# A change to a kernel

A Trainium2 kernel in raw Bass for eight cores. Each change is traced through the code before it is run; then its result is given, and at the end why.

## The reference

~~~python
import jax, jax.numpy as jnp
from jax import lax
import numpy as np
D_MODEL = 1024
BATCH = 8
SEQ = 2048
DEPTH = 1
D_MIX = D_MODEL
RET_WIDTH = D_MIX // 2
POOL_WIDTH = D_MIX - RET_WIDTH
RET_HEADS = 4
RET_HEAD_DIM = RET_WIDTH // RET_HEADS
RET_CHUNK = 128
ROPE_BASE = 10000.0
POOL_WINDOWS = (2, 4, 8, 16)
POOL_GROUPS = len(POOL_WINDOWS)
POOL_GROUP_DIM = POOL_WIDTH // POOL_GROUPS
IN_COLS = 4 * RET_WIDTH + POOL_WIDTH
N_GROUPS = 4
EXPERTS_PER_GROUP = 8
N_EXPERTS = N_GROUPS * EXPERTS_PER_GROUP
TOP_K_INNER = 2
D_EXPERT = 256
ALPHA = (2.0 * DEPTH) ** 0.25
BETA = (8.0 * DEPTH) ** -0.25
LN_EPS = 1e-5
kernel_name = "hymba_retention_pool_hiermoe_deepnorm_adaln"
def _layer_norm(x, w=None, b=None):
    xf = x.astype(jnp.float32)
    mu = jnp.mean(xf, axis=-1, keepdims=True)
    var = jnp.mean(jnp.square(xf - mu), axis=-1, keepdims=True)
    y = (xf - mu) * lax.rsqrt(var + LN_EPS)
    if w is not None:
        y = y * w.astype(jnp.float32) + b.astype(jnp.float32)
    return y.astype(x.dtype)
def _rotary(t, cos, sin):
    t1, t2 = jnp.split(t, 2, axis=-1)
    return jnp.concatenate([t1 * cos - t2 * sin, t1 * sin + t2 * cos], axis=-1)
def _retention(q, k, v):
    B, S, H, Dh = q.shape
    nc = S // RET_CHUNK
    lg = jnp.log1p(-jnp.exp2(-5.0 - jnp.arange(H, dtype=jnp.float32)))
    qc = q.reshape(B, nc, RET_CHUNK, H, Dh)
    kc = k.reshape(B, nc, RET_CHUNK, H, Dh)
    vc = v.reshape(B, nc, RET_CHUNK, H, Dh)
    i = jnp.arange(RET_CHUNK, dtype=jnp.float32)
    rel = i[:, None] - i[None, :]
    dmat = jnp.where(rel[None] >= 0, jnp.exp(jnp.maximum(rel, 0.0)[None] * lg[:, None, None]), 0.0)
    scores = jnp.einsum('bnchd,bnmhd->bnhcm', qc, kc) * dmat[None, None]
    intra = jnp.einsum('bnhcm,bnmhd->bnchd', scores, vc)
    k_decay = jnp.exp((RET_CHUNK - 1.0 - i)[None, :] * lg[:, None])
    kv = jnp.einsum('bnmhd,hm,bnmhe->nbhde', kc, k_decay, vc)
    chunk_decay = jnp.exp(RET_CHUNK * lg)[None, :, None, None]
    def step(state, kv_n):
        return state * chunk_decay + kv_n, state
    _, prev = lax.scan(step, jnp.zeros((B, H, Dh, Dh), jnp.float32), kv)
    q_decay = jnp.exp((i + 1.0)[:, None] * lg[None, :])
    cross = jnp.einsum('bnchd,nbhde,ch->bnche', qc, prev, q_decay)
    return (intra + cross).reshape(B, S, H, Dh)
def _multi_scale_pool(p):
    B, S, _ = p.shape
    pf = p.astype(jnp.float32)
    cs = jnp.concatenate([jnp.zeros((B, 1, POOL_WIDTH), jnp.float32), jnp.cumsum(pf, axis=1)], axis=1)
    t = jnp.arange(S)
    outs = []
    for g, w in enumerate(POOL_WINDOWS):
        lo_c, hi_c = g * POOL_GROUP_DIM, (g + 1) * POOL_GROUP_DIM
        csg = cs[:, :, lo_c:hi_c]
        upper = csg[:, 1:]
        lower = jnp.pad(csg[:, :S - w + 1], ((0, 0), (w - 1, 0), (0, 0)))
        count = jnp.minimum(t + 1, w).astype(jnp.float32)[None, :, None]
        outs.append((upper - lower) / count - pf[:, :, lo_c:hi_c])
    return jnp.stack(outs, axis=2)
def _hier_moe(u, w_group, b_group, w_router, b_router, w1, w3, w2):
    T = u.shape[0]
    gp = jax.nn.softmax((u @ w_group + b_group).astype(jnp.float32), axis=-1)
    g_prob, g_idx = lax.top_k(gp, 1)
    el = (u @ w_router + b_router).astype(jnp.float32).reshape(T, N_GROUPS, EXPERTS_PER_GROUP)
    sel = jnp.take_along_axis(el, g_idx[:, :, None], axis=1)[:, 0]
    top_v, top_i = lax.top_k(sel, TOP_K_INNER)
    cw = g_prob * jax.nn.softmax(top_v, axis=-1)
    within = jnp.einsum('tk,tke->te', cw, jax.nn.one_hot(top_i, EXPERTS_PER_GROUP, dtype=jnp.float32))
    gates = (jax.nn.one_hot(g_idx[:, 0], N_GROUPS, dtype=jnp.float32)[:, :, None] * within[:, None, :]).astype(u.dtype)
    y = jnp.zeros_like(u)
    for grp in range(N_GROUPS):
        h = jax.nn.silu(jnp.einsum('td,edf->tef', u, w1[grp])) * jnp.einsum('td,edf->tef', u, w3[grp])
        h = h * gates[:, grp, :, None]
        y = y + jnp.einsum('tef,efd->td', h, w2[grp])
    return y
def setup_inputs(seed: int = 0) -> dict:
    key = jax.random.key(seed)
    ks = jax.random.split(key, 24)
    D = D_MODEL
    nrm = jax.random.normal
    col_gain = jnp.concatenate([
        jnp.ones((2 * RET_WIDTH,), jnp.float32),
        jnp.full((RET_WIDTH,), BETA, jnp.float32),
        jnp.ones((RET_WIDTH,), jnp.float32),
        jnp.full((POOL_WIDTH,), BETA, jnp.float32),
    ])
    return {
        "x": nrm(ks[0], (BATCH, SEQ, D), jnp.float32),
        "c": nrm(ks[1], (BATCH, D), jnp.float32),
        "positions": jnp.broadcast_to(jnp.arange(SEQ, dtype=jnp.int32), (BATCH, SEQ)),
        "w_ada": nrm(ks[2], (DEPTH, D, 6 * D), jnp.float32) * D ** -0.5,
        "b_ada": 0.02 * nrm(ks[3], (DEPTH, 6 * D), jnp.float32),
        "w_in": nrm(ks[4], (DEPTH, D, IN_COLS), jnp.float32) * D ** -0.5 * col_gain,
        "ret_gn_w": 1.0 + 0.02 * nrm(ks[5], (DEPTH, RET_WIDTH), jnp.float32),
        "w_pool": nrm(ks[6], (DEPTH, POOL_GROUPS, POOL_GROUP_DIM, POOL_GROUP_DIM), jnp.float32) * POOL_GROUP_DIM ** -0.5,
        "pool_scale": 1.0 + 0.02 * nrm(ks[7], (DEPTH, POOL_WIDTH), jnp.float32),
        "w_out": nrm(ks[8], (DEPTH, D_MIX, D), jnp.float32) * D_MIX ** -0.5 * BETA,
        "ln1_w": 1.0 + 0.02 * nrm(ks[9], (DEPTH, D), jnp.float32),
        "ln1_b": 0.02 * nrm(ks[10], (DEPTH, D), jnp.float32),
        "w_group": nrm(ks[11], (DEPTH, D, N_GROUPS), jnp.float32) * D ** -0.5,
        "b_group": 0.01 * nrm(ks[12], (DEPTH, N_GROUPS), jnp.float32),
        "w_router": nrm(ks[13], (DEPTH, D, N_EXPERTS), jnp.float32) * D ** -0.5,
        "b_router": 0.01 * nrm(ks[14], (DEPTH, N_EXPERTS), jnp.float32),
        "w1": nrm(ks[15], (DEPTH, N_GROUPS, EXPERTS_PER_GROUP, D, D_EXPERT), jnp.float32) * D ** -0.5 * BETA,
        "w3": nrm(ks[16], (DEPTH, N_GROUPS, EXPERTS_PER_GROUP, D, D_EXPERT), jnp.float32) * D ** -0.5 * BETA,
        "w2": nrm(ks[17], (DEPTH, N_GROUPS, EXPERTS_PER_GROUP, D_EXPERT, D), jnp.float32) * D_EXPERT ** -0.5 * BETA,
        "ln2_w": 1.0 + 0.02 * nrm(ks[18], (DEPTH, D), jnp.float32),
        "ln2_b": 0.02 * nrm(ks[19], (DEPTH, D), jnp.float32),
    }
def reference(x, c, positions, w_ada, b_ada, w_in, ret_gn_w, w_pool, pool_scale, w_out,
              ln1_w, ln1_b, w_group, b_group, w_router, b_router, w1, w3, w2, ln2_w, ln2_b):
    B, S, D = x.shape
    inv_freq = ROPE_BASE ** (-jnp.arange(0, RET_HEAD_DIM, 2, dtype=jnp.float32) / RET_HEAD_DIM)
    ang = positions.astype(jnp.float32)[..., None] * inv_freq
    cos, sin = jnp.cos(ang)[:, :, None, :], jnp.sin(ang)[:, :, None, :]
    c_act = jax.nn.silu(c)
    for l in range(DEPTH):
        ada = (c_act @ w_ada[l] + b_ada[l])[:, None, :]
        shift1, scale1, gate1, shift2, scale2, gate2 = jnp.split(ada, 6, axis=-1)
        u = _layer_norm(x) * (1.0 + scale1) + shift1
        proj = u @ w_in[l]
        q, k, v, g, p = jnp.split(proj, [RET_WIDTH, 2 * RET_WIDTH, 3 * RET_WIDTH, 4 * RET_WIDTH], axis=-1)
        hs = (B, S, RET_HEADS, RET_HEAD_DIM)
        qr = _rotary(q.reshape(hs).astype(jnp.float32), cos, sin)
        kr = _rotary(k.reshape(hs).astype(jnp.float32), cos, sin) * RET_HEAD_DIM ** -0.5
        r = _retention(qr, kr, v.reshape(hs).astype(jnp.float32))
        r_mu = jnp.mean(r, axis=-1, keepdims=True)
        r_var = jnp.mean(jnp.square(r - r_mu), axis=-1, keepdims=True)
        r = ((r - r_mu) * lax.rsqrt(r_var + LN_EPS)).reshape(B, S, RET_WIDTH) * ret_gn_w[l]
        ret_out = jax.nn.silu(g) * r.astype(x.dtype)
        pooled = _multi_scale_pool(p).astype(x.dtype)
        pool_out = jnp.einsum('bsgc,gcd->bsgd', pooled, w_pool[l]).reshape(B, S, POOL_WIDTH) * pool_scale[l]
        mix = jnp.concatenate([ret_out, pool_out], axis=-1) @ w_out[l]
        x = _layer_norm(ALPHA * x + gate1 * mix, ln1_w[l], ln1_b[l])
        u2 = _layer_norm(x) * (1.0 + scale2) + shift2
        y = _hier_moe(u2.reshape(B * S, D), w_group[l], b_group[l], w_router[l], b_router[l],
                      w1[l], w3[l], w2[l]).reshape(B, S, D)
        x = _layer_norm(ALPHA * x + gate2 * y, ln2_w[l], ln2_b[l])
    return x
~~~

## The kernel

This version passes the check below. Parts that the changes do not touch are left out, as marked.

~~~python
import numpy as np
from contextlib import ExitStack
import concourse.bass as bass
import concourse.mybir as mybir
from concourse.bass_utils import run_bass_kernel_spmd
F32 = mybir.dt.float32
BF16 = mybir.dt.bfloat16
I32 = mybir.dt.int32
ALU = mybir.AluOpType
AF = mybir.ActivationFunctionType
AX = mybir.AxisListType
T = 2048
D = 1024
NT = 16
H = 4
NE = 32
ALPHA = 2.0 ** 0.25
LN_EPS = 1e-5
POOL_WINDOWS = (2, 4, 8, 16)
BIG = 1.0e9
TWO_PI = float(2.0 * np.pi)
CAP = 256
NOV = 15
NU = NE + NOV
NHI = 96
NSLOT = 7
NUG = 4
WORDER = (4, 1, 0, 2, 3)
ENGS = ("pe", "act", "dve", "pool", "sp")
GRAN = 16
DMA_SEMS = {"sp": 24, "pool": 24}
class Prog:
    def __init__(self):
        self.ops = []
        self.bulk = []
        self.reg = {}
        self.state = {}
        self.bounds = []
        self.regs = {}
    def region(self, name, off, n):
        self.reg[name] = (off, n)
    def _keys(self, name):
        r = self.reg.get(name)
        if r is None:
            return (name,)
        return range(r[0] // GRAN, (r[0] + r[1] + GRAN - 1) // GRAN)
    def _add(self, eng, fns, reads, writes, cost, mb, rank):
        if eng in ("act", "dve"):
            pr = [r for r in reads if r.startswith("pb")]
            reads = [r for r in reads if not r.startswith("pb")]
            writes = list(writes) + pr
        i = len(self.ops)
        preds = set()
        for name in reads:
            for k in self._keys(name):
                s = self.state.setdefault(k, [None, []])
                if s[0] is not None:
                    preds.add(s[0])
                s[1].append(i)
        for name in writes:
            for k in self._keys(name):
# ... lines 62 to 66 left out
        preds.discard(i)
        self.ops.append([eng, fns, preds, cost, mb, rank])
        return i
    def op(self, eng, fn, reads=(), writes=(), cost=0.3, rank=0.0):
        fns = fn if isinstance(fn, list) else [fn]
        return self._add(eng, fns, reads, writes, cost, None, rank)
    def dma(self, eng, fn, reads=(), writes=(), mb=0.5, cost=None, rank=0.0, chain=0, after=()):
        c = cost if cost is not None else (0.45 if eng == "sp" else 0.7)
        i = self._add(eng, [fn], reads, writes, c, mb, rank)
        self.ops[i][2].update(after)
        if chain:
            if len(self.bulk) >= chain:
                self.ops[i][2].add(self.bulk[-chain])
            self.bulk.append(i)
        return i
    def schedule(self):
        n = len(self.ops)
        succ = [[] for _ in range(n)]
        left = [0] * n
        for i, o in enumerate(self.ops):
            left[i] = len(o[2])
            for p in o[2]:
                succ[p].append(i)
        lat = {"pe": 0.45, "act": 0.2, "dve": 0.15, "pool": 0.25, "sp": 0.2}
        free = {e: 0.0 for e in ENGS}
        est = [0.0] * n
        ready = {e: [] for e in ENGS}
        for i in range(n):
            if not left[i]:
                ready[self.ops[i][0]].append(i)
        order = []
        self.starts = {}
# ... lines 99 to 136 left out
    def emit(self, nc, stack):
# ... lines 138 to 145 left out
        for i in order:
# ... lines 147 to 168 left out
            if mb is None:
                cnt[eng] += 1
                info[i] = (eng, cnt[eng], dict(sn), len(info))
                streams[eng].append((list(waits.items()), fns, eng))
            else:
                dval[key] = dval.get(key, 0) + 16
                info[i] = (key, dval[key], dict(sn), len(info))
                streams[eng].append((list(waits.items()), fns, key))
        sems = {}
        for e in ENGS:
            sems[e] = stack.enter_context(nc.semaphore("s_" + e))
        for key in dval:
            sems[key] = stack.enter_context(nc.semaphore("d_%s_%d" % (key[1], key[2])))
# ... lines 182 to 204 left out
def _consts():
# ... lines 206 to 220 left out
    amat = np.zeros((128, 3, 4, 128), np.float64)
    for g, w in enumerate(POOL_WINDOWS):
        for t in range(128):
            cnt0 = min(t + 1, w)
# ... lines 225 to 236 left out
    rcst[:, 160:192] = CAP * np.arange(32)[None, :]
    rcst[:, 192:224] = (CAP * (NE - 1) - CAP * np.arange(32))[None, :]
    rcst[:, 224:239] = np.arange(15)[None, :]
    rcst[:, 239] = m
# ... lines 241 to 249 left out
def c_act(n):
    return 0.2 + n * 0.00083
def c_dve(n):
    return 0.16 + n * 0.00105
def build_nc():
    consts, CD = _consts()
    nc = bass.Bass("TRN2", target_bir_lowering=False)
    def din(name, shape, dt=F32):
        return nc.dram_tensor(name, list(shape), dt, kind="ExternalInput").ap()
    x = din("x", [T, D])
    cols = din("cols", [128, 64])
    pos = din("pos", [1, T], I32)
    w_ada = din("w_ada", [128, 12 * 4096])
    w_in = din("w_in", [128, 5 * 4096])
    w_pool = din("w_pool", [128, 512])
    w_out = din("w_out", [128, 8192])
    ln1w = din("ln1w", [1, D]); ln1b = din("ln1b", [1, D])
    ln2w = din("ln2w", [1, D]); ln2b = din("ln2b", [1, D])
    wr = din("wr", [128, 288]); br = din("br", [1, 36])
    w123 = din("w123", [NE * 128, 6144])
    c_rt = din("rcst", [128, 256]); c_tri = din("tri", [128, 128])
    c_ident = din("ident", [128, 128]); c_perm = din("perm", [128, 128])
    c_mask = din("mask", [128, 512]); c_small = din("small", [128, 16]); c_amat = din("amat", [128, 1536])
    out = nc.dram_tensor("out", [T, D], F32, kind="ExternalOutput").ap()
    u2d = nc.dram_tensor("u2d", [T, D], BF16, kind="Internal").ap()
    ytok = nc.dram_tensor("ytok", [2 * T, D], F32, kind="Internal").ap()
    P = Prog()
    P.bounds += [("bw", NE * 128 - 1), ("bt", T - 1), ("by", 2 * T - 1)]
    X, CAT, WO, S0 = 0, 16384, 24576, 28672
    st = ExitStack()
    with st:
        M = st.enter_context(nc.sbuf_tensor("M", [128, 50648], F32))
        RC = st.enter_context(nc.sbuf_tensor("RC", [128, 1536], F32))
        G2 = st.enter_context(nc.sbuf_tensor("G2", [128, 1024], F32))
        pps = [st.enter_context(nc.psum_tensor("pp%d" % i, [128, 1024], F32)) for i in range(4)]
        def pb(i):
            return pps[i // 2][:, (i % 2) * 512:(i % 2 + 1) * 512]
        def pbb(i):
            return pb(i).bitcast(BF16)
        def pp(i):
            return pps[i][:, :]
        def B(names, off, ncol, dt=F32, pat=None, **kw):
            for nm in (names if isinstance(names, (list, tuple)) else [names]):
                P.region(nm, off, ncol)
            v = M[:, off:off + ncol]
            if dt != F32:
                v = v.bitcast(dt)
            if pat:
                v = v.rearrange(pat, **kw)
            return v
        rc_at = [0]
        def C(ncol, dt=F32):
            v = RC[:, rc_at[0]:rc_at[0] + ncol]
            rc_at[0] += ncol
            return v.bitcast(dt) if dt != F32 else v
        def dve(fn, reads, writes, cost, **kw):
            return P.op("dve", fn, reads, writes, cost, **kw)
        def act(fn, reads, writes, cost, **kw):
            return P.op("act", fn, reads, writes, cost, **kw)
        def pe(fns, reads, writes, cost, **kw):
            return P.op("pe", fns, reads, writes, cost, **kw)
        ident = C(128); identb = C(64, BF16); permb = C(64, BF16)
        colsb = C(64)
# ... lines 313 to 316 left out
        br_b = C(36); stat = C(256); gst_all = C(160); adaT = C(128); rcst = C(256); negh = C(4)
        wsl = {}
        for j, blk in enumerate(WORDER):
            wsl[blk] = B("win%d" % blk, X + j * 2048, 2048, BF16, "p (k n) -> p k n", k=8)
        uTb = [B(["uT%d_%d" % (i, k) for k in range(0)], X + 10240 + i * 2048, 2048, BF16, "p (k t) -> p k t", k=8) for i in range(2)]
        for i in range(2):
            for k in range(8):
                P.region("uT%d_%d" % (i, k), X + 10240 + i * 2048 + k * 256, 256)
        xn = [B("xn%d" % i, X + 14336 + i * 512, 512, BF16) for i in range(4)]
        ada = [B("ada%d" % i, (CAT + i * 2048) if i < 4 else (WO + (i - 4) * 2048), 2048, BF16, "p (k n) -> p k n", k=8) for i in range(6)]
        cat = []
        for t in range(NT):
            cat.append(B([], CAT + t * 512, 512, BF16, "p (k t) -> p k t", k=8))
            P.region("catlo%d" % t, CAT + t * 512, 256)
            P.region("cathi%d" % t, CAT + t * 512 + 256, 256)
        catall = M[:, CAT:CAT + 8192].bitcast(BF16).rearrange("p (n k t) -> p n k t", n=16, k=8)
        wout = B("wout", WO, 4096, BF16, "p (k d) -> p k d", k=8)
        for k in range(8):
            P.region("wout%d" % k, WO + k * 512, 512)
        s_ = S0
        cs_all = B([], s_, 2048); sn_all = B([], s_ + 2048, 2048)
        for b in range(4):
# ... lines 339 to 357 left out
        NV = 6
        vt = [B("v%d" % i, s_ + 16128 + i * 256, 256, BF16) for i in range(NV)]
        kt = [B("kt%d" % i, s_ + 17664 + i * 256, 256, BF16) for i in range(2)]
        S = B("S", s_ + 18176, 512)
        prev = [B("prev%d" % i, s_ + 18688 + i * 256, 256, BF16) for i in range(2)]
        maskT = B("maskT", s_ + 19200, 512, F32, "p (h c) -> p h c", h=4)
        sT = [B("sT%d" % i, s_ + 19712 + i * 256, 256, BF16, "p (h c) -> p h c", h=4) for i in range(2)]
        sg = [B("sg%d" % i, s_ + 20224 + i * 256, 256, BF16) for i in range(2)]
        ro = [B("ro%d" % i, s_ + 20736 + i * 256, 256, BF16) for i in range(2)]
        rn = B("rn", s_ + 21248, 512)
        amat0 = B("amat0", s_ + 21248, 512, F32, "p (g t) -> p g t", g=4)
        t_posi = B("posi", s_ + 9472, 512, I32)
        t_rr = B("rr", s_ + 10496, 512); t_nf = B("nf", s_ + 11008, 512)
        gate_b = G2[:, 0:1024]
        def ada_load(j):
            sl = j if j < 4 else 4 + j % 2
            P.dma("pool", lambda e: e.dma_start(out=ada[sl].rearrange("p k n -> p (k n)"), in_=w_ada[:, j * 4096:(j + 1) * 4096]),
                  writes=["ada%d" % sl], mb=2.0, chain=2)
        def win_load(blk):
            j = WORDER.index(blk)
            P.dma("pool", lambda e: e.dma_start(out=wsl[blk].rearrange("p k n -> p (k n)"), in_=w_in[:, j * 4096:(j + 1) * 4096]),
                  writes=["win%d" % blk], mb=2.0, chain=2)
        def x_buf(t):
            return (xie[t], "xie%d" % t) if t < 4 else (xin[t % 2], "xin%d" % (t % 2))
        def x_load(t):
            xb, kx = x_buf(t)
            P.dma("sp", lambda e: e.dma_start(out=xb, in_=x[t * 128:(t + 1) * 128, :]), writes=[kx])
        P.op("pool", lambda e: e.memset(negh, -0.5), [], ["negh"], 0.1)
        P.dma("sp", lambda e: e.dma_start(out=colsb, in_=cols), writes=["colsb"], mb=0.03)
        for j in (0, 2):
            ada_load(j)
        P.dma("sp", lambda e: e.dma_start(out=ident, in_=c_ident), writes=["ident"], mb=0.06)
        P.dma("sp", lambda e: e.dma_start(out=sm, in_=c_small), writes=["sm"], mb=0.01)
        P.op("act", lambda e: e.activation(out=cbf, in_=ccol, func=AF.Silu), ["colsb"], ["cbf"], 1.5)
        dve(lambda e: e.tensor_copy(out=identb, in_=ident), ["ident"], ["identb"], 0.23)
# ... lines 393 to 398 left out
        posi = cs_all.bitcast(I32)
        P.dma("sp", lambda e: e.dma_start(out=posi, in_=pos.partition_broadcast(128)), writes=["cs%d" % b for b in range(4)], mb=1.0)
        for b in range(4):
            bs = slice(b * 512, (b + 1) * 512)
# ... lines 403 to 416 left out
        def ada_chunk(j):
            sl = j if j < 4 else 4 + j % 2
            bank = 6 + j % 2
            c0 = j * 4
            fns = []
            for i in range(4):
                for k in range(8):
                    fns.append(lambda e, i=i, k=k: e.matmul(pb(bank)[:, i:i + 1], lhsT=ada[sl][:, k, i * 128:(i + 1) * 128], rhs=cbf[:, k:k + 1],
                                                           start=(k == 0), stop=(k == 7)))
            pe(fns, ["cbf", "ada%d" % sl], ["pb%d" % bank], 3.6)
            addv = 1.0 if j in (2, 3, 8, 9) else 0.0
            dve(lambda e: e.scalar_tensor_tensor(out=adaCol[:, c0:c0 + 4], in0=pb(bank)[:, 0:4], scalar=addv, in1=bcol[:, c0:c0 + 4], op0=ALU.add, op1=ALU.add),
# ... lines 429 to 432 left out
        def gate_row(j0, dst, key, mul):
            c0 = j0 * 4
            pe([lambda e: e.transpose(out=pb(5)[0:8, 0:128], in_=adaCol[:, c0:c0 + 8], identity=ident)],
               ["adaCol%d" % j0, "adaCol%d" % (j0 + 1), "ident"], ["pb5"], 0.3)
            dve(lambda e: e.tensor_copy(out=adaT[0:8, :], in_=pb(5)[0:8, 0:128]), ["pb5"], ["adaT"], 0.3)
            for hh in range(2):
                pe([lambda e, hh=hh, i=i: e.matmul(pb(6 + hh)[:, i * 128:(i + 1) * 128],
                                                   lhsT=ident[0:8, hh * 4 + i:hh * 4 + i + 1].to_broadcast([8, 128]),
                                                   rhs=adaT[0:8, :], start=True, stop=True) for i in range(4)],
                   ["adaT", "ident"], ["pb%d" % (6 + hh)], 1.6)
            act(lambda e: e.activation(out=dst, in_=pp(3), func=AF.Copy, scale=mul), ["pb6", "pb7"], [key], c_act(1024))
        def ln_tail(col0, key, eps, two=False):
            s1, s2, nm, rs = [stat[:, col0 + i:col0 + i + 1] for i in range(4)]
            dve(lambda e: e.tensor_scalar(out=nm, in0=s1, scalar1=-1.0 / 1024.0, scalar2=None, op0=ALU.mult), [key + "s1"], [key + "nm"], 0.13)
            dve(lambda e: e.scalar_tensor_tensor(out=rs, in0=s1, scalar=nm, in1=s2, op0=ALU.mult, op1=ALU.add), [key + "s1", key + "nm", key + "s2"], [key + "rs"], 0.15)
            dve(lambda e: e.tensor_scalar(out=rs, in0=rs, scalar1=1024.0 * eps, scalar2=None, op0=ALU.add), [key + "rs"], [key + "rs"], 0.13)
            P.op("pool", lambda e: e.tensor_tensor(out=rs, in0=rs, in1=negh[:, 0:1], op=ALU.pow), [key + "rs", "negh"], [key + "rs"], 0.65)
            return nm, rs
        def a1_tile(t):
            i = t % 4
            xb, kx = x_buf(t)
            if t >= 4:
                x_load(t)
            c0 = (t % 16) * 4
            key = "A%d" % t
            act(lambda e: e.activation(out=xn[i], in_=xb, func=AF.Square, accum_out=stat[:, c0 + 1:c0 + 2]), [kx], ["xn%d" % i, key + "s2"], 1.25)
            act(lambda e: e.activation(out=xn[i], in_=xb, func=AF.Copy, accum_out=stat[:, c0:c0 + 1]), [kx], ["xn%d" % i, key + "s1"], 1.25)
            nm, rs = ln_tail(c0, key, LN_EPS)
            dve(lambda e: e.tensor_scalar(out=xn[i], in0=xb, scalar1=nm, scalar2=rs, op0=ALU.add, op1=ALU.mult), [kx, key + "nm", key + "rs"], ["xn%d" % i], 0.81)
        def a1_block(b):
            u = uTb[b % 2]
            for j in range(4):
                bank = j % 2
                pe([lambda e, i=i, kk=kk, j=j, bank=bank: e.transpose(out=pbb(bank)[:, kk * 512 + i * 128:kk * 512 + (i + 1) * 128],
                                                      in_=xn[i][:, (2 * j + kk) * 128:(2 * j + kk + 1) * 128], identity=identb)
                    for i in range(4) for kk in range(2)],
                   ["xn%d" % i for i in range(4)] + ["identb"], ["pb%d" % bank], 0.95)
                for kk in range(2):
                    kc = 2 * j + kk
                    act(lambda e, kc=kc, kk=kk, bank=bank: e.activation(out=u[:, kc, :], in_=pbb(bank)[:, kk * 512:(kk + 1) * 512], func=AF.Identity,
                                                                        scale=adaCol[:, 8 + kc:9 + kc], bias=adaCol[:, kc:kc + 1]),
                        ["pb%d" % bank] + ["adaCol%d" % c for c in (kc // 4, 2 + kc // 4)], ["uT%d_%d" % (b % 2, kc)], 0.78)
        prc = [0]
        def pr_bank():
            prc[0] += 1
            return 2 + prc[0] % 2
        def tok_proj(t, blk):
            b = t // 4
            u = uTb[b % 2]
            bank = pr_bank()
            is_ = slice((t % 4) * 128, (t % 4 + 1) * 128)
            pe([lambda e, kc=kc: e.matmul(pb(bank), lhsT=u[:, kc, is_], rhs=wsl[blk][:, kc, :], start=(kc == 0), stop=(kc == 7)) for kc in range(8)],
               ["uT%d_%d" % (b % 2, kc) for kc in range(8)] + ["win%d" % blk], ["pb%d" % bank], 1.8)
            return bank
        def p_tile(t):
            bank = tok_proj(t, 4)
            pc = ptok[t % 2]
            pq = ptok[(t - 1) % 2]
            act(lambda e: e.activation(out=pc, in_=pb(bank), func=AF.Copy), ["pb%d" % bank], ["ptok%d" % (t % 2)], 0.62)
            fns = []
            for g in range(4):
                gs = slice(g * 128, (g + 1) * 128)
                rhs = amat0[:, g, :] if t == 0 else amat[:, 0, g, :]
                fns.append(lambda e, gs=gs, rhs=rhs: e.matmul(pb(4)[:, gs], lhsT=pc[:, gs], rhs=rhs, start=True, stop=(t == 0)))
                if t > 0:
                    fns.append(lambda e, gs=gs, g=g: e.matmul(pb(4)[:, gs], lhsT=pq[:, gs], rhs=amat[:, 1, g, :], start=False, stop=True))
            rd = ["ptok%d" % (t % 2)] + (["amat0"] if t == 0 else ["amat", "ptok%d" % ((t - 1) % 2)])
            pe(fns, rd, ["pb4"], 2.0)
            act(lambda e: e.activation(out=pooled[:, t % 4], in_=pb(4).rearrange("p (g t) -> p g t", g=4), func=AF.Copy), ["pb4"], ["pooled%d" % (t % 4)], 0.62)
        def v_tile(t):
            bank = tok_proj(t, 2)
            act(lambda e: e.activation(out=vt[t % NV], in_=pb(bank), func=AF.Copy), ["pb%d" % bank], ["v%d" % (t % NV)], 0.62)
        def pool_block(b):
            for g in range(4):
                pe([lambda e, g=g: e.matmul(pb(4), lhsT=wpool[:, g, :], rhs=pooled[:, :, g, :], start=True, stop=True)],
                   ["wpool"] + ["pooled%d" % i for i in range(4)], ["pb4"], 0.25)
                act(lambda e, g=g: e.activation(out=catall[:, b * 4:(b + 1) * 4, 4 + g, :], in_=pb(4).rearrange("p (n t) -> p n t", n=4),
                                                func=AF.Identity, scale=psc[:, g:g + 1]),
                    ["pb4", "colsb"], ["cathi%d" % (b * 4 + i) for i in range(4)], 0.7)
        ru = [0]
        def rot(b, which, h):
            u = uTb[b % 2]
            bank = pr_bank()
            hs = slice(h * 128, (h + 1) * 128)
            c = ru[0] % 2
            ru[0] += 1
            bs = slice(b * 512, (b + 1) * 512)
            pe([lambda e, kc=kc: e.matmul(pb(bank), lhsT=wsl[which][:, kc, hs], rhs=u[:, kc, :], start=(kc == 0), stop=(kc == 7)) for kc in range(8)],
               ["uT%d_%d" % (b % 2, kc) for kc in range(8)] + ["win%d" % which], ["pb%d" % bank], 1.8)
            act(lambda e: e.activation(out=qb[c], in_=pb(bank), func=AF.Copy), ["pb%d" % bank], ["qb%d" % c], 0.62)
            pe([lambda e: e.matmul(pb(4), lhsT=permb, rhs=qb[c], start=True, stop=True)], ["permb", "qb%d" % c], ["pb4"], 0.25)
            dve(lambda e: e.tensor_tensor(out=rt1[c], in0=pb(bank), in1=cs_all[:, bs], op=ALU.mult), ["pb%d" % bank, "cs%d" % b], ["rt1%d" % c], 0.69)
            dve(lambda e: e.tensor_tensor(out=rt2[c], in0=pb(4), in1=sn_all[:, bs], op=ALU.mult), ["pb4", "sn%d" % b], ["rt2%d" % c], 0.69)
            dst = (qT if which == 0 else krT)[b % 2]
            P.op("pool", lambda e: e.tensor_tensor(out=dst[:, h, :], in0=rt1[c], in1=rt2[c], op=ALU.add), ["rt1%d" % c, "rt2%d" % c],
                 ["%s%d_%d" % ("qk"[which], b % 2, h)], 1.27)
        rb = [0]
        def r_bank():
            rb[0] += 1
            return 5 + rb[0] % 2
        def ret_a(t):
            b = t // 4
            is_ = slice((t % 4) * 128, (t % 4 + 1) * 128)
            kr, qr = krT[b % 2], qT[b % 2]
            kk = ["k%d_%d" % (b % 2, h) for h in range(4)]
            kq = ["q%d_%d" % (b % 2, h) for h in range(4)]
            v = vt[t % NV]
            kv = "v%d" % (t % NV)
            hsl = [slice(h * 128, (h + 1) * 128) for h in range(4)]
            act(lambda e: e.activation(out=prev[t % 2], in_=S, func=AF.Copy), ["S"], ["prev%d" % (t % 2)], 0.63)
            b1 = r_bank()
            pe([lambda e, h=h: e.matmul(pb(b1)[:, hsl[h]], lhsT=kr[:, h, is_], rhs=qr[:, h, is_], start=True, stop=True) for h in range(4)],
               kk + kq, ["pb%d" % b1], 0.5)
            dve(lambda e: e.tensor_tensor(out=sT[t % 2], in0=pb(b1).rearrange("p (h c) -> p h c", h=4), in1=maskT, op=ALU.mult),
                ["pb%d" % b1, "maskT"], ["sT%d" % (t % 2)], 0.69)
            if t < NT - 1:
                b0 = r_bank()
                pe([lambda e, h=h: e.transpose(out=pbb(b0)[:, hsl[h]], in_=kr[:, h, is_], identity=identb) for h in range(4)],
                   kk + ["identb"], ["pb%d" % b0], 0.5)
                dve(lambda e: e.tensor_tensor(out=kt[t % 2].rearrange("p (h d) -> p h d", h=4), in0=pbb(b0)[:, 0:512].rearrange("p (h d) -> p h d", h=4),
                                              in1=vdec.unsqueeze(2).to_broadcast([128, 4, 128]), op=ALU.mult),
                    ["pb%d" % b0, "sm"], ["kt%d" % (t % 2)], 0.69)
                b2 = r_bank()
                pe([lambda e, h=h: e.matmul(pb(b2)[:, hsl[h]], lhsT=kt[t % 2][:, hsl[h]], rhs=v[:, hsl[h]], start=True, stop=True) for h in range(4)],
                   ["kt%d" % (t % 2), kv], ["pb%d" % b2], 0.5)
                for h in range(4):
                    dve(lambda e, h=h: e.scalar_tensor_tensor(out=S[:, hsl[h]], in0=S[:, hsl[h]], scalar=CD[h], in1=pb(b2)[:, hsl[h]], op0=ALU.mult, op1=ALU.add),
                        ["pb%d" % b2], ["S"], 0.29)
            bg = tok_proj(t, 3)
            act(lambda e: e.activation(out=sg[t % 2], in_=pb(bg), func=AF.Silu), ["pb%d" % bg], ["sg%d" % (t % 2)], 0.62)
            fns = []
            for h in range(4):
                fns.append(lambda e, h=h: e.matmul(pb(7)[:, hsl[h]], lhsT=sT[t % 2][:, h, :], rhs=v[:, hsl[h]], start=True, stop=False))
                fns.append(lambda e, h=h: e.matmul(pb(7)[:, hsl[h]], lhsT=qr[:, h, is_], rhs=prev[t % 2][:, hsl[h]], start=False, stop=True))
            pe(fns, ["sT%d" % (t % 2), kv, "prev%d" % (t % 2)] + kq, ["pb7"], 0.95)
            g0 = (t % 4) * 40
            gs_, gm, gr = gst_all[:, g0:g0 + 24], gst_all[:, g0 + 24:g0 + 32], gst_all[:, g0 + 32:g0 + 36]
            gk = "gs%d" % (t % 4)
            for h in range(4):
                dve(lambda e, h=h: e.bn_stats(out=gs_[:, h * 6:(h + 1) * 6], in_=pb(7)[:, hsl[h]]), ["pb7"], [gk + "s%d" % h], 0.29)
            for h in range(4):
                dve(lambda e, h=h: e.bn_aggr(out=gm[:, h * 2:(h + 1) * 2], in_=gs_[:, h * 6:(h + 1) * 6]), [gk + "s%d" % h], [gk + "m%d" % h], 0.18)
            gms = [gk + "m%d" % h for h in range(4)]
            dve(lambda e: e.tensor_tensor(out=gr, in0=gm.rearrange("p (h two) -> p h two", two=2)[:, :, 1], in1=epsq, op=ALU.add), gms + ["sm"], [gk + "r"], 0.15)
            P.op("pool", lambda e: e.tensor_tensor(out=gr, in0=gr, in1=negh, op=ALU.pow), [gk + "r", "negh"], [gk + "r"], 1.0)
            for h in range(4):
                dve(lambda e, h=h: e.tensor_scalar(out=rn[:, hsl[h]], in0=pb(7)[:, hsl[h]], scalar1=gm[:, 2 * h:2 * h + 1], scalar2=gr[:, h:h + 1],
                                                   op0=ALU.subtract, op1=ALU.mult), ["pb7", gk + "r"] + gms, ["rn"], 0.29)
            dve(lambda e: e.tensor_tensor(out=ro[t % 2], in0=rn, in1=sg[t % 2], op=ALU.mult), ["rn", "sg%d" % (t % 2)], ["ro%d" % (t % 2)], 0.69)
        def ret_b(t):
            hsl = [slice(h * 128, (h + 1) * 128) for h in range(4)]
            b3 = r_bank()
            pe([lambda e, h=h: e.transpose(out=pbb(b3)[:, hsl[h]], in_=ro[t % 2][:, hsl[h]], identity=identb) for h in range(4)],
               ["ro%d" % (t % 2), "identb"], ["pb%d" % b3], 0.5)
            act(lambda e: e.activation(out=cat[t][:, 0:4, :], in_=pbb(b3)[:, 0:512].rearrange("p (h t) -> p h t", h=4), func=AF.Copy),
                ["pb%d" % b3], ["catlo%d" % t], 0.62)
# ... lines 589 to 592 left out
        late = [P.bulk[2]]
        P.dma("pool", lambda e: e.dma_start(out=permb, in_=c_perm), writes=["permb"], mb=0.06)
        P.dma("pool", lambda e: e.dma_start(out=wpool.rearrange("p g d -> p (g d)"), in_=w_pool), writes=["wpool"], mb=0.25, after=late)
        P.dma("sp", lambda e: e.dma_start(out=amat0, in_=c_amat[:, 0:512]), writes=["amat0"], mb=0.25, after=late)
        P.dma("sp", lambda e: e.dma_start(out=amat.rearrange("p k g t -> p (k g t)"), in_=c_amat[:, 512:1536]), writes=["amat"], mb=0.5, after=late)
        a1_block(0)
        win_load(1)
        win_load(0)
        win_load(2)
        win_load(3)
        lastw = [P.bulk[-2]]
        P.dma("sp", lambda e: e.dma_start(out=maskT.rearrange("p h c -> p (h c)"), in_=c_mask), writes=["maskT"], mb=0.25, after=[early])
        P.op("pool", lambda e: e.memset(S, 0.0), [], ["S"], 0.5)
        ada_load(4)
        ada_load(5)
        for b in range(4):
            for i in range(4):
                t = b * 4 + i
                p_tile(t)
                rot(b, 1, i)
                rot(b, 0, i)
                if b < 3:
                    a1_tile(t + 4)
                if t % 2 == 1 and t < 16:
                    j = 4 + t // 2
                    ada_chunk(j)
                    if j + 2 < 12:
                        ada_load(j + 2)
                if b > 0:
                    v_tile(t - 4)
                    ret_a(t - 4)
                    if t - 5 >= 0:
                        ret_b(t - 5)
            pool_block(b)
            if b < 3:
                a1_block(b + 1)
        acc = [B("acc%d" % t, X + t * 1024, 1024) for t in range(NT)]
        xin2 = [B("xin2%d" % i, S0 + i * 1024, 1024) for i in range(2)]
        xn2 = [B("xn2%d" % i, S0 + 2048 + i * 1024, 1024) for i in range(2)]
        u2f = [B("u2f%d" % i, S0 + 4096 + i * 1024, 1024, F32, "p (k t) -> p k t", k=8) for i in range(2)]
        ln1w_b = B("ln1w", S0 + 6144, 1024); ln1b_b = B("ln1b", S0 + 7168, 1024)
        sc2_b = B("sc2b", S0 + 8192, 1024); sh2_b = B("sh2b", S0 + 9216, 1024)
        junk = B("junk", S0 + 10240, 512, BF16)
        lgt_all = B([], S0 + 10752, 576, F32, "p (n c) -> p n c", n=16)
        for t in range(NT):
            P.region("lgt%d" % t, S0 + 10752 + t * 36, 36)
        P.region("lgt", S0 + 10752, 576)
        def a5_head():
            P.dma("pool", lambda e: e.dma_start(out=wout.rearrange("p k d -> p (k d)"), in_=w_out), writes=["wout"], mb=4.2)
            gate_row(4, gate_b, "gate_b", 1.0)
            for k in range(8):
                if k < 4:
                    dve(lambda e, k=k: e.scalar_tensor_tensor(out=wout[:, k, :], in0=wout[:, k, :], scalar=gnc[:, k:k + 1], in1=gate_b, op0=ALU.mult, op1=ALU.mult),
                        ["gate_b", "colsb"], ["wout%d" % k], 1.2)
                else:
                    dve(lambda e, k=k: e.tensor_tensor(out=wout[:, k, :], in0=wout[:, k, :], in1=gate_b, op=ALU.mult), ["gate_b"], ["wout%d" % k], 1.2)
            P.dma("sp", lambda e: e.dma_start(out=ln1w_b, in_=ln1w.partition_broadcast(128)), writes=["ln1w"], after=lastw)
            P.dma("sp", lambda e: e.dma_start(out=ln1b_b, in_=ln1b.partition_broadcast(128)), writes=["ln1b"], after=lastw)
            act(lambda e: e.activation(out=ln1w_b, in_=ln1w_b, func=AF.Copy, scale=32.0), ["ln1w"], ["ln1w"], c_act(1024))
            gate_row(8, sc2_b, "sc2b", 1.0)
            gate_row(6, sh2_b, "sh2b", 1.0)
            gate_row(10, gate_b, "gate_b", 1.0 / ALPHA)
            P.dma("sp", lambda e: e.dma_start(out=rcst, in_=c_rt), writes=["rcst"], mb=0.13, after=lastw)
            P.dma("sp", lambda e: e.dma_start(out=wr_sb.rearrange("p k n -> p (k n)"), in_=wr), writes=["wr"], mb=0.15, after=lastw)
            P.dma("sp", lambda e: e.dma_start(out=br_b, in_=br.partition_broadcast(128)), writes=["brb"], mb=0.02, after=lastw)
        def a5(t):
            i = t % 2
            xb = xin2[i]
            at = acc[t]
            ka = "acc%d" % t
            P.dma("sp", lambda e: e.dma_start(out=xb, in_=x[t * 128:(t + 1) * 128, :]), writes=["xin2%d" % i])
            mp = 3 if (t >= 8 and t % 2) else 0
            mk = ["pb%d" % (2 * mp), "pb%d" % (2 * mp + 1)]
            for hh in range(2):
                pe([lambda e, kc=kc, hh=hh: e.matmul(pb(2 * mp + hh), lhsT=cat[t][:, kc, :], rhs=wout[:, kc, hh * 512:(hh + 1) * 512],
                                                     start=(kc == 0), stop=(kc == 7)) for kc in range(8)],
                   ["catlo%d" % t, "cathi%d" % t, "wout"], [mk[hh]], 1.8)
            c1, c2 = 64 + t * 4, 128 + t * 4
            k1, k2 = "L%d" % t, "M%d" % t
            dve(lambda e: e.scalar_tensor_tensor(out=at, in0=xb, scalar=ALPHA, in1=pp(mp), op0=ALU.mult, op1=ALU.add, accum_out=stat[:, c1:c1 + 1]),
                ["xin2%d" % i] + mk, [ka, k1 + "s1"], 1.32)
            act(lambda e: e.activation(out=junk, in_=at, func=AF.Square, accum_out=stat[:, c1 + 1:c1 + 2]), [ka], ["junk", k1 + "s2"], 1.25)
            nm, rs = ln_tail(c1, k1, LN_EPS)
            dve(lambda e: e.scalar_tensor_tensor(out=at, in0=at, scalar=nm, in1=ln1w_b, op0=ALU.add, op1=ALU.mult), ["ln1w", k1 + "nm"], [ka], 1.24)
            dve(lambda e: e.scalar_tensor_tensor(out=at, in0=at, scalar=rs, in1=ln1b_b, op0=ALU.mult, op1=ALU.add, accum_out=stat[:, c2:c2 + 1]),
                ["ln1b", k1 + "rs"], [ka, k2 + "s1"], 1.32)
            act(lambda e: e.activation(out=junk, in_=at, func=AF.Square, accum_out=stat[:, c2 + 1:c2 + 2]), [ka], ["junk", k2 + "s2"], 1.25)
            nm2, rs2 = ln_tail(c2, k2, LN_EPS)
            xq = xn2[i]
            kx = "xn2%d" % i
            dve(lambda e: e.scalar_tensor_tensor(out=xq, in0=at, scalar=nm2, in1=sc2_b, op0=ALU.add, op1=ALU.mult), [ka, "sc2b", k2 + "nm"], [kx], 1.24)
            dve(lambda e: e.scalar_tensor_tensor(out=xq, in0=xq, scalar=rs2, in1=sh2_b, op0=ALU.mult, op1=ALU.add), ["sh2b", k2 + "rs"], [kx], 1.24)
            P.dma("pool", lambda e: e.dma_start(out=u2d[t * 128:(t + 1) * 128, :], in_=xq), reads=[kx], writes=["u2d%d" % t], mb=0.5)
            for hf in range(2):
                pe([lambda e, kc=kc: e.transpose(out=pb(2 + kc // 4)[:, (kc % 4) * 128:(kc % 4 + 1) * 128], in_=xq[:, kc * 128:(kc + 1) * 128], identity=ident)
                    for kc in range(hf * 4, hf * 4 + 4)], [kx, "ident"], ["pb%d" % (2 + hf)], 0.8)
            act(lambda e: e.activation(out=u2f[i].rearrange("p k t -> p (k t)"), in_=pp(1), func=AF.Copy), ["pb2", "pb3"], ["u2f%d" % i], c_act(1024))
            pe([lambda e, kc=kc: e.matmul(pb(4)[:, 0:36], lhsT=u2f[i][:, kc, :], rhs=wr_sb[:, kc, :], start=(kc == 0), stop=(kc == 7)) for kc in range(8)],
               ["u2f%d" % i, "wr"], ["pb4"], 2.6)
            dve(lambda e: e.tensor_tensor(out=lgt_all[:, t, :], in0=pb(4)[:, 0:36], in1=br_b, op=ALU.add), ["pb4", "brb"], ["lgt%d" % t], 0.19)
        wbase = [S0 + 12080, S0 + 15152, S0 + 18224, CAT, CAT + 3072, CAT + 6144, CAT + 9216]
        wflat = [B("w%d" % i, o, 3072, BF16) for i, o in enumerate(wbase)]
        w1s = [M[:, o:o + 1024].bitcast(BF16).rearrange("p (k f) -> p k f", k=8) for o in wbase]
        w3s = [M[:, o + 1024:o + 2048].bitcast(BF16).rearrange("p (k f) -> p k f", k=8) for o in wbase]
        w2s = [M[:, o + 2048:o + 3072].bitcast(BF16).rearrange("p (c d) -> p c d", c=2) for o in wbase]
        ug = [B("ug%d" % i, S0 + i * 512, 512, BF16) for i in range(2 * NUG)]
        IX = S0 + 4096
        gidx = B("gidx", IX, 96, I32); sidx = B("sidx", IX + 96, 96, I32); gslot = B("gslot", IX + 192, 96); widx = B("widx", IX + 288, 16, I32)
        uTg = [B([], S0 + 4400 + i * 1024, 1024, BF16, "p (k t) -> p k t", k=8) for i in range(2)]
        for i in range(2):
            for a in range(2):
                P.region("uTg%d%d" % (i, a), S0 + 4400 + i * 1024 + a * 512, 512)
        hT = [B("hT%d" % i, S0 + 6448 + i * 256, 256, BF16, "p (c t) -> p c t", c=2) for i in range(2)]
        s_t = [B("s_t%d" % i, S0 + 6960 + i * 512, 512) for i in range(2)]
        yst = [B("yst%d" % i, S0 + 7984 + i * 1024, 1024) for i in range(4)]
        seq = list(range(6))
        rest = list(range(6, NE))
        ov = list(range(NE, NU))
        while rest or ov:
            if ov:
                seq.append(ov.pop(0))
            seq += rest[:2]
            rest = rest[2:]
        def load_w(s):
            if s >= NU:
                return
            u = seq[s]
            sl = s % NSLOT
            if u < NE:
                P.dma("pool", lambda e: e.dma_start(out=wflat[sl], in_=w123[u * 128:(u + 1) * 128, :]), writes=["w%d" % sl], mb=3.1)
            else:
                P.dma("pool", lambda e: e.indirect_dma_start(
                    out=wflat[sl], out_offset=None, in_=w123, in_offset=bass.IndirectOffsetOnAxis(ap=widx[:, u - NE:u - NE + 1], axis=0),
                    bounds_check=P.regs["bw"], oob_is_err=False), reads=["widx"], writes=["w%d" % sl], mb=0.6, cost=1.05)
        a5_head()
        for i in range(4):
            v_tile(12 + i)
            ret_a(12 + i)
            ret_b(11 + i)
            a5(2 * i)
            a5(2 * i + 1)
        ret_b(15)
        for s in range(3):
            load_w(s)
        for t in range(8, NT):
            a5(t)
            if t == 9:
                load_w(3)
            if t == 14:
                load_w(4)
        load_w(5)
        Q = S0 + 4400
# ... lines 745 to 748 left out
        SC = CAT + 9216
# ... lines 750 to 752 left out
        def sb_(off, ncol, dt=F32):
            v = M[:, Q + off:Q + off + ncol]
            return v.bitcast(dt) if dt != F32 else v
# ... lines 756 to 768 left out
        io15 = rcst[:, 224:239]; pcol = rcst[:, 239:240]; thr7 = rcst[:, 240:247]; ep1 = rcst[:, 1:33]
        P.dma("sp", lambda e: e.dma_start(out=trif, in_=c_tri), writes=["trif"], mb=0.06)
        dve(lambda e: e.memset(onesb, 1.0), [], ["onesb"], 0.1)
        dve(lambda e: e.tensor_copy(out=trib, in_=trif), ["trif"], ["trib"], 0.23)
        L4 = lgt_all[:, :, 32:36]
        g3 = lambda ap_: ap_.rearrange("p (n c) -> p n c", n=16)
        bc = lambda ap_, c: ap_.unsqueeze(2).to_broadcast([128, 16, c])
        def dv(fn, reads=(), cost=0.16, writes=("rB",)):
            dve(fn, ["rB"] + list(reads), list(writes), cost)
        def dm(fn, reads=(), cost=0.16):
            dve(fn, ["rM"] + list(reads), ["rM"], cost)
        def dw(fn, reads=(), cost=0.6):
            dve(fn, ["rW"] + list(reads), ["rW"], cost)
        for i in range(2):
            dm(lambda e, i=i: e.memset(cpad[i], 0.0))
# ... lines 784 to 819 left out
        for k, mk in enumerate((m1, m2)):
# ... lines 821 to 872 left out
        def gather(s):
            if s >= NU:
                return
            u = seq[s]
            for tt in range(2):
                b_ = (s % NUG) * 2 + tt
                col = u * 2 + tt
                P.dma("pool", lambda e, b_=b_, col=col: e.indirect_dma_start(
                    out=ug[b_], out_offset=None, in_=u2d, in_offset=bass.IndirectOffsetOnAxis(ap=gidx[:, col:col + 1], axis=0),
                    bounds_check=P.regs["bt"], oob_is_err=False),
                    reads=["gidx"] + ["u2d%d" % n for n in range(NT)], writes=["ug%d" % b_], mb=0.15, cost=1.05)
# ... lines 884 to 899 left out
        def stage1(s):
            sl = s % NSLOT
            pr = s % 2
            d_ = uTg[pr]
            for a, ws in enumerate((w1s, w3s)):
                pe([lambda e, ws=ws, k=k, fc=fc, a=a: e.matmul(pb(2 + a)[:, fc * 256:(fc + 1) * 256], lhsT=ws[sl][:, k, fc * 128:(fc + 1) * 128],
                                                          rhs=d_[:, k, :], start=(k == 0), stop=(k == 7)) for fc in range(2) for k in range(8)],
                   ["w%d" % sl, "uTg%d0" % pr, "uTg%d1" % pr], ["pb%d" % (2 + a)], 2.1)
            act(lambda e: e.activation(out=s_t[pr], in_=pb(2), func=AF.Silu), ["pb2"], ["s_t%d" % pr], 0.62)
            dve(lambda e: e.tensor_tensor(out=hT[pr].rearrange("p c t -> p (c t)"), in0=pb(3), in1=s_t[pr], op=ALU.mult), ["pb3", "s_t%d" % pr], ["hT%d" % pr], 0.69)
# ... lines 910 to 969 left out
_CACHE = {}
def kernel(x, c, positions, w_ada, b_ada, w_in, ret_gn_w, w_pool, pool_scale, w_out,
           ln1_w, ln1_b, w_group, b_group, w_router, b_router, w1, w3, w2, ln2_w, ln2_b):
    if "nc" not in _CACHE:
# ... lines 974 to 978 left out
    def rows(w, n):
        return f(w).reshape(8, 128, n, 512).transpose(1, 2, 0, 3)
    win = rows(w_in[0], 5)[:, list(WORDER)]
    shared = dict(
        w_ada=f(rows(w_ada[0], 12)).reshape(128, 12 * 4096), w_in=f(win).reshape(128, 5 * 4096),
# ... lines 984 to 988 left out
        w123=f(np.concatenate([
            np.asarray(w1[0]).reshape(NE, 8, 128, 256).transpose(0, 2, 1, 3).reshape(NE * 128, 2048),
            np.asarray(w3[0]).reshape(NE, 8, 128, 256).transpose(0, 2, 1, 3).reshape(NE * 128, 2048),
            np.asarray(w2[0]).reshape(NE, 2, 128, D).transpose(0, 2, 1, 3).reshape(NE * 128, 2048)], axis=1)),
# ... lines 993 to 1007 left out
~~~

## The check

Each version is built for the chip and then run in the instruction-level simulator with its race detector on. The run must end, and the outputs must be finite and agree with the reference within bounds. A version can fail by a data race, a semaphore race, a deadlock, NaN or inf, wrong values, a read of memory that it has not written, or a refusal by the build. The simulator fills memory that was never written with NaN and refuses most reads of bytes that still belong to an earlier tile.

## Change 1, to the kernel above

~~~diff
--- before.py
+++ after.py
@@ -24,6 +24,7 @@
 NU = NE + NOV
 NHI = 96
 NSLOT = 7
+STAGED = [u for u in range(6, NE) if u % 3][:16]
 NUG = 4
 WORDER = (4, 1, 0, 2, 3)
 ENGS = ("pe", "act", "dve", "pool", "sp")
@@ -33,6 +34,7 @@
     def __init__(self):
         self.ops = []
         self.bulk = []
+        self.stg = []
         self.reg = {}
         self.state = {}
         self.bounds = []
@@ -272,6 +274,7 @@
     c_mask = din("mask", [128, 512]); c_small = din("small", [128, 16]); c_amat = din("amat", [128, 1536])
     out = nc.dram_tensor("out", [T, D], F32, kind="ExternalOutput").ap()
     u2d = nc.dram_tensor("u2d", [T, D], BF16, kind="Internal").ap()
+    wbf = nc.dram_tensor("wbf", [len(STAGED) * 128, 6144], BF16, kind="Internal").ap()
     ytok = nc.dram_tensor("ytok", [2 * T, D], F32, kind="Internal").ap()
     P = Prog()
     P.bounds += [("bw", NE * 128 - 1), ("bt", T - 1), ("by", 2 * T - 1)]
@@ -371,11 +374,11 @@
         gate_b = G2[:, 0:1024]
         def ada_load(j):
             sl = j if j < 4 else 4 + j % 2
-            P.dma("pool", lambda e: e.dma_start(out=ada[sl].rearrange("p k n -> p (k n)"), in_=w_ada[:, j * 4096:(j + 1) * 4096]),
+            P.dma("pool", lambda e: e.dma_start(out=ada[sl].rearrange("p k n -> p (k n)"), in_=w_ada[:, j * 4096:(j + 1) * 4096], max_dma_last_dim=1024),
                   writes=["ada%d" % sl], mb=2.0, chain=2)
         def win_load(blk):
             j = WORDER.index(blk)
-            P.dma("pool", lambda e: e.dma_start(out=wsl[blk].rearrange("p k n -> p (k n)"), in_=w_in[:, j * 4096:(j + 1) * 4096]),
+            P.dma("pool", lambda e: e.dma_start(out=wsl[blk].rearrange("p k n -> p (k n)"), in_=w_in[:, j * 4096:(j + 1) * 4096], max_dma_last_dim=1024),
                   writes=["win%d" % blk], mb=2.0, chain=2)
         def x_buf(t):
             return (xie[t], "xie%d" % t) if t < 4 else (xin[t % 2], "xin%d" % (t % 2))
@@ -605,10 +608,22 @@
         P.op("pool", lambda e: e.memset(S, 0.0), [], ["S"], 0.5)
         ada_load(4)
         ada_load(5)
+        gate = [0]
+        def stage_w(after):
+            i = len(P.stg)
+            if i >= len(STAGED):
+                return
+            u = STAGED[i]
+            P.stg.append(P.dma("pool", lambda e: e.dma_start(out=wbf[i * 128:(i + 1) * 128, :], in_=w123[u * 128:(u + 1) * 128, :], max_dma_last_dim=1024), writes=["wb%d" % u], mb=4.2, after=after))
+            if i:
+                P.ops[P.stg[-1]][2].add(P.stg[-2])
         for b in range(4):
             for i in range(4):
                 t = b * 4 + i
+                if t >= 4:
+                    stage_w([gate[0]])
                 p_tile(t)
+                gate[0] = len(P.ops) - 1
                 rot(b, 1, i)
                 rot(b, 0, i)
                 if b < 3:
@@ -627,7 +642,7 @@
             if b < 3:
                 a1_block(b + 1)
         acc = [B("acc%d" % t, X + t * 1024, 1024) for t in range(NT)]
-        xin2 = [B("xin2%d" % i, S0 + i * 1024, 1024) for i in range(2)]
+        xin2 = [B("xin2%d" % i, o, 1024) for i, o in enumerate((S0, S0 + 1024, X + 14336, X + 15360))]
         xn2 = [B("xn2%d" % i, S0 + 2048 + i * 1024, 1024) for i in range(2)]
         u2f = [B("u2f%d" % i, S0 + 4096 + i * 1024, 1024, F32, "p (k t) -> p k t", k=8) for i in range(2)]
         ln1w_b = B("ln1w", S0 + 6144, 1024); ln1b_b = B("ln1b", S0 + 7168, 1024)
@@ -657,10 +672,10 @@
             P.dma("sp", lambda e: e.dma_start(out=br_b, in_=br.partition_broadcast(128)), writes=["brb"], mb=0.02, after=lastw)
         def a5(t):
             i = t % 2
-            xb = xin2[i]
+            xb = xin2[t % 4]
             at = acc[t]
             ka = "acc%d" % t
-            P.dma("sp", lambda e: e.dma_start(out=xb, in_=x[t * 128:(t + 1) * 128, :]), writes=["xin2%d" % i])
+            P.dma("sp", lambda e: e.dma_start(out=xb, in_=x[t * 128:(t + 1) * 128, :]), writes=["xin2%d" % (t % 4)])
             mp = 3 if (t >= 8 and t % 2) else 0
             mk = ["pb%d" % (2 * mp), "pb%d" % (2 * mp + 1)]
             for hh in range(2):
@@ -670,7 +685,7 @@
             c1, c2 = 64 + t * 4, 128 + t * 4
             k1, k2 = "L%d" % t, "M%d" % t
             dve(lambda e: e.scalar_tensor_tensor(out=at, in0=xb, scalar=ALPHA, in1=pp(mp), op0=ALU.mult, op1=ALU.add, accum_out=stat[:, c1:c1 + 1]),
-                ["xin2%d" % i] + mk, [ka, k1 + "s1"], 1.32)
+                ["xin2%d" % (t % 4)] + mk, [ka, k1 + "s1"], 1.32)
             act(lambda e: e.activation(out=junk, in_=at, func=AF.Square, accum_out=stat[:, c1 + 1:c1 + 2]), [ka], ["junk", k1 + "s2"], 1.25)
             nm, rs = ln_tail(c1, k1, LN_EPS)
             dve(lambda e: e.scalar_tensor_tensor(out=at, in0=at, scalar=nm, in1=ln1w_b, op0=ALU.add, op1=ALU.mult), ["ln1w", k1 + "nm"], [ka], 1.24)
@@ -718,15 +733,20 @@
                 return
             u = seq[s]
             sl = s % NSLOT
-            if u < NE:
-                P.dma("pool", lambda e: e.dma_start(out=wflat[sl], in_=w123[u * 128:(u + 1) * 128, :]), writes=["w%d" % sl], mb=3.1)
+            if u in STAGED:
+                i = STAGED.index(u)
+                P.dma("sp", lambda e: e.dma_start(out=wflat[sl], in_=wbf[i * 128:(i + 1) * 128, :]), reads=["wb%d" % u], writes=["w%d" % sl], mb=1.6)
+            elif u < NE:
+                P.dma("pool", lambda e: e.dma_start(out=wflat[sl], in_=w123[u * 128:(u + 1) * 128, :], max_dma_last_dim=1024), writes=["w%d" % sl], mb=3.1)
             else:
                 P.dma("pool", lambda e: e.indirect_dma_start(
                     out=wflat[sl], out_offset=None, in_=w123, in_offset=bass.IndirectOffsetOnAxis(ap=widx[:, u - NE:u - NE + 1], axis=0),
                     bounds_check=P.regs["bw"], oob_is_err=False), reads=["widx"], writes=["w%d" % sl], mb=0.6, cost=1.05)
         a5_head()
         for i in range(4):
+            stage_w([gate[0]])
             v_tile(12 + i)
+            gate[0] = len(P.ops) - 1
             ret_a(12 + i)
             ret_b(11 + i)
             a5(2 * i)
~~~

### Trace

1. The hunks, in order.
   - `STAGED` is a new module list of expert numbers.
   - `self.stg` is a new list in `Prog`.
   - `wbf` is an internal DRAM tensor, `[len(STAGED) * 128, 6144]` BF16.
   - `ada_load` and `win_load` gain `max_dma_last_dim=1024`.
   - `stage_w` and `gate` are added: pool-queue DMAs from `w123` to `wbf`, keys `wb<u>`, called for `t >= 4` and again in the later four-trip loop.
   - `xin2` grows from two buffers to four, the new ones at `X + 14336` and `X + 15360`.
   - `a5` indexes `xin2` by `t % 4` in its buffer, its DMA key and its first DVE read.
   - `load_w` takes staged experts from `wbf` on `sp`. Other direct loads gain the size argument.

2. `STAGED` is `[u for u in range(6, NE) if u % 3][:16]`. With NE = 32 the values are 7, 8, 10, 11, 13, 14, 16, 17, 19, 20, 22, 23, 25, 26, 28, 29, and 31 is cut off. That is 16 entries, so `wbf` has 2048 rows of 6144 BF16 elements, about 25 MB of DRAM. NE is defined above the list.

3. Are all 16 staging copies recorded? In the main loop `t >= 4` holds for t = 4 to 15, giving 12 calls and i = 0 to 11. The loop after `a5_head()` makes 4 more, i = 12 to 15. First trip: u = 7, rows 0 to 127. Middle trip i = 8: u = 19, rows 1024 to 1151. Last trip i = 15: u = 29, rows 1920 to 2047. The lambda's `i` and `u` are locals of a separate `stage_w` call, so nothing binds late. All 16 blocks are written.

4. Does a reader come earlier in the record than its writer? The printed early calls are `load_w(0)` to `load_w(5)`, and `seq = list(range(6))` makes those experts 0 to 5, none staged. Continuing `seq`: s = 6 is 32, s = 7 is 6, s = 8 is 7, so the first staged load is s = 8. `load_w(5)` is printed after every staging call, and no printed call has a larger s. Calls for s ≥ 6 are in left-out lines that follow it. The key `wb7` has no region, so `_keys` returns the name itself, and the reader's `reads=["wb%d" % u]` finds the writer through `s[0]`. For u = 7, `STAGED.index(7)` is 0, the same rows the writer used. The DRAM read-after-write edge exists.

5. Is that edge a real ordering across queues? The Trainium skill's DMA page says a shared queue gives no order, and that a dependent DMA must wait for the first one's full completion semaphore. Here `streams[eng].append((list(waits.items()), fns, key))` attaches waits to the `sp` DMA, and each pool DMA counts on its key by `dval[key] = dval.get(key, 0) + 16`. The lines that turn predecessors into waits, and the reuse of the 24 keys per queue, are partly left out in `emit`; the edge is handed to the same mechanism under the same rules, whose inner lines cannot be checked here.

6. Are the new transfers legal? The staging copy reads FP32 and writes BF16, a cast, which the skill's DMA page allows only from GpSimd. It is issued on `"pool"`. The reload is BF16 `wbf` to BF16 `wflat[sl]`, no cast, so `sp` may issue it. Shapes: `wflat` is 3072 FP32 columns bitcast to BF16, 6144, matching the 6144 columns of a `wbf` row. The direct path also rounded FP32 to BF16 in its DMA, so the weights are rounded once either way.

7. Does the piece limit divide the rows? 4096 / 1024 = 4 and 6144 / 1024 = 6. A staged copy thus has about 768 pieces, 48 per engine over 16 engines. The argument's own semantics are not shown by any printed line; the Trainium skill does not say. A small uncertainty remains about the builder accepting it.

8. Can the added edges make a cycle? At t = 4 `gate[0]` is the index of the last op of `p_tile(3)`. In the late loop the first call uses the end of `p_tile(15)`, then the ends of `v_tile(12)`, `v_tile(13)` and `v_tile(14)`. The chain adds `P.stg[-2]` as a predecessor of `P.stg[-1]`. Each predecessor has a smaller index than its op, so the dependency graph stays acyclic. `bulk` is untouched because staging passes no `chain`, so `late = [P.bulk[2]]` and `lastw = [P.bulk[-2]]` keep their meaning.

9. What occupies `X + 14336` to `X + 16384` before the new buffers? `xn` lies at `X + 14336 + i * 512`, i = 0 to 3, exactly this span. Its last read is `a1_block(3)`, recorded at b = 2. The first load into `xin22` is `a5(2)`, after `a5_head`. Both names are regions, so the GRAN keys coincide and the load depends on those PE reads. `uTb` ends at `X + 10240 + 4096 = X + 14336`, so the later projections of tiles 12 to 15 are not touched.

10. Do the buffers collide with `acc`? `acc14` starts at `X + 14336` and `acc15` at `X + 15360`, so `xin22` is `acc14` and `xin23` is `acc15`. Suspicion: is a finished `acc14` overwritten by a later x load? Uses of `xin22` are t = 2, 6, 10, 14 and of `xin23` t = 3, 7, 11, 15. Tiles 14 and 15 are the last users, and the `acc` they make is theirs. At t = 10 the load goes to `X + 14336` and the output to `acc10` at `X + 10240`: disjoint. No finished value is lost.

11. At t = 14 the DVE op has `out=at` and `in0=xb` on identical addresses, with `in1=pp(mp)` in PSUM. Is an in-place step safe? Element k is read at the address where element k is written, with no shift; the skill's VectorE warning concerns partial overlap in a two-port mode, and this op has a PSUM operand, which that page says excludes the mode. The op is in both the read and write lists of the same keys, and `preds.discard(i)` removes the self-edge. Next, `act(... AF.Square ...)` reads `[ka]` after the write. Load t = 14 waits for t = 10's read of the same keys. It closes.

12. Key names: the DMA writes `"xin2%d" % (t % 4)` and the DVE reads the same string; names 20 to 23 are all registered by `enumerate` of four offsets. The older `xin0` and `xin1` differ. `xn2`, `u2f` and the PSUM banks still use `i = t % 2`, unchanged. `wb` names begin with neither `pb` nor any registered region name.

13. Does moving a `w` slot load to `sp` lose a write-after-read edge? `writes=["w%d" % sl]` is kept, with slot s % 7; s = 8 goes to slot 1, whose earlier PE reads in `stage1` name `w1`. The edge comes from keys, not from the queue.

14. Weighing: no fault was found. The riskiest new access is the x load that lands on `acc14` and `acc15`; it is closed by the `t % 4` rotation, which gives those addresses last to tiles 14 and 15 themselves. The DRAM staging is closed by `reads=["wb%d" % u]`. Left over are the hidden semaphore reuse in `emit` and the builder's handling of `max_dma_last_dim`. The forecast is a pass.

Verdict before the run: it passes the check (chance of passing: 86 in 100).

### Result

The version passed the check. It also gave the right result on a Trainium2 chip.

## Why change 1 passed

A near version produced NaN or inf:

~~~text
NonfiniteError: wbf has 786432 nan elements, 100%
~~~

From that version to this one:

~~~diff
--- before.py
+++ after.py
@@ -25,5 +25,5 @@
 NHI = 96
 NSLOT = 7
-STAGED = [u for u in range(6, NE) if u % 3]
+STAGED = [u for u in range(6, NE) if u % 3][:16]
 NUG = 4
 WORDER = (4, 1, 0, 2, 3)
~~~

The place most easily broken is the match between blocks staged and blocks read back. `wbf` is internal DRAM; only `stage_w` writes it, one expert per call, and its guard `if i >= len(STAGED)` stops surplus calls but does not supply missing ones. The printed calls number 16: twelve under `if t >= 4:` (t = 4 to 15) and four in the loop after `a5_head()`. `load_w` reads from `wbf` for every `u in STAGED`. `[:16]` keeps the two counts equal.

The near version lacks that slice. `range(6, NE)` without multiples of 3 holds 17 experts, the last being 31. Its block, rows 2048 to 2175, is never written, yet `load_w` fetches it. The message's 786432 elements are 128 × 6144, exactly one expert's block; 100% most likely means that whole read. The key `wb31` has no writer, so the dependency rule in `_add` finds nothing to wait for and raises no complaint. The deciding rule comes from the check: memory never written is NaN. With the slice, expert 31 takes the direct `w123` load.

The trace in hindsight. The forecast was right. Steps 2 and 3 decided it: 16 entries with 31 "cut off", and 12 + 4 calls that write all of them; the near version's message confirms that count. One detail of step 12 is false: the PSUM banks do not use `i = t % 2`, because `mp` is 3 only for odd `t` from 8 on and 0 otherwise, and banks 2, 3 and 4 are fixed; they are unchanged, as the step says, so its conclusion stands. Step 4 placed the later `load_w` calls in left-out lines, and step 5 rested on `emit`'s unprinted wait lines. Step 7 left open what the builder does with `max_dma_last_dim`. The simulator pass shows that the builder accepts it and that the detector found no missing order; the chip run, reported separately, gave the right result.

To carry over. When a change stages data through a DRAM buffer in calls spread over loops, count the calls that write blocks against the list that sizes the buffer and selects its reads. A guard against too many calls does not catch too few.
